# A change to a kernel

A Trainium2 kernel in raw Bass. Each change is traced through the code before it is run; then its result is given, and at the end why.

## The inputs

From the reference program:

~~~python
D_MODEL = 1024
BATCH = 1
SEQ = 512
DEPTH = 2
DEC_BATCH = 1
DEC_SEQ = 32
PAST_LEN = 256
CHUNK = 64
N_A_LAYERS = DEPTH // 2
N_B_LAYERS = DEPTH - N_A_LAYERS
CONV_CH = D_MODEL
CONV_WIDTH = 31
N_HEADS = 16
QK_NOPE = 64
QK_ROPE = 32
V_HEAD = 64
KV_LORA = 256
Q_LORA = 512
ROPE_THETA = 10000.0
QBLOCK = 128
NORM_EPS = 1e-6
ATTN_SCALE = 1.0 / math.sqrt(QK_NOPE + QK_ROPE)
kernel_name = 'yoco_conformer_conv_mla_stream_step'
_drawn_inputs = setup_inputs
def setup_inputs(seed: int = 0) -> dict:
    key = jax.random.key(seed)
    ks = jax.random.split(key, 24)
    f32 = jnp.float32
    nrm = lambda k, shape, fan: jax.random.normal(k, shape, f32) * (fan ** -0.5)
    gain = lambda k, shape: 1.0 + 0.05 * jax.random.normal(k, shape, f32)
    small = lambda k, shape: 0.02 * jax.random.normal(k, shape, f32)
    return {
        'x_prompt': jax.random.normal(ks[0], (BATCH, SEQ, D_MODEL), f32),
        'x_sample': jax.random.normal(ks[1], (DEC_BATCH, DEC_SEQ, D_MODEL), f32),
        'state_conv': jax.random.normal(ks[2], (N_A_LAYERS, DEC_BATCH, CONV_WIDTH - 1, CONV_CH), f32),
        'cache_kv_latent': jax.random.normal(ks[3], (DEC_BATCH, PAST_LEN, KV_LORA), f32),
        'cache_k_rope': jax.random.normal(ks[4], (DEC_BATCH, PAST_LEN, QK_ROPE), f32),
        'g_pre': gain(ks[5], (DEPTH, D_MODEL)),
        'g_post': gain(ks[6], (DEPTH, D_MODEL)),
        'w_a_in': nrm(ks[7], (N_A_LAYERS, D_MODEL, 3 * CONV_CH), D_MODEL),
        'w_a_dw': nrm(ks[8], (N_A_LAYERS, CONV_WIDTH, CONV_CH), CONV_WIDTH),
        'b_a_dw': small(ks[9], (N_A_LAYERS, CONV_CH)),
        'g_a_ln': gain(ks[10], (N_A_LAYERS, CONV_CH)),
        'b_a_ln': small(ks[11], (N_A_LAYERS, CONV_CH)),
        'w_a_out': nrm(ks[12], (N_A_LAYERS, CONV_CH, D_MODEL), CONV_CH),
        'g_kv_in': gain(ks[13], (D_MODEL,)),
        'w_kv_a': nrm(ks[14], (D_MODEL, KV_LORA + QK_ROPE), D_MODEL),
        'g_kv_a': gain(ks[15], (KV_LORA,)),
        'w_kv_b': nrm(ks[16], (KV_LORA, N_HEADS * (QK_NOPE + V_HEAD)), KV_LORA),
        'w_b_in': nrm(ks[17], (N_B_LAYERS, D_MODEL, Q_LORA + N_HEADS * V_HEAD), D_MODEL),
        'g_q_a': gain(ks[18], (N_B_LAYERS, Q_LORA)),
        'w_q_b': nrm(ks[19], (N_B_LAYERS, Q_LORA, N_HEADS * (QK_NOPE + QK_ROPE)), Q_LORA),
        'w_b_out': nrm(ks[20], (N_B_LAYERS, N_HEADS * V_HEAD, D_MODEL), N_HEADS * V_HEAD),
    }
def setup_inputs(seed=0):
    import zlib
    import numpy as np
    out = dict(_drawn_inputs(seed))
    spreads = {}
    factors = {}
    for name, (base, spread) in spreads.items():
        noise = np.random.default_rng([zlib.crc32(name.encode()), seed]).standard_normal(out[name].shape)
        drawn = base * np.exp(spread * noise) if base else spread * noise
        out[name] = __import__('jax').numpy.asarray(drawn.astype(out[name].dtype))
    for name, factor in factors.items():
        out[name] = (out[name] * factor).astype(out[name].dtype)
    return out
~~~

## The kernel

This version passes the check below. Parts that the changes do not touch are left out, as marked.

~~~python
from contextlib import ExitStack
import concourse.bass as bass
from concourse import mybir
F32 = mybir.dt.float32
F32R = mybir.dt.float32r
BF16 = mybir.dt.bfloat16
ALU = mybir.AluOpType
ACT = mybir.ActivationFunctionType
AX_X = mybir.AxisListType.X
P = 128
D = 1024
KD = D // P
# ... lines 13 to 25 left out
WIDTH = 31
# ... lines 27 to 35 left out
STAGES = 5
# ... lines 37 to 48 left out
U_AO = U_IN + 8 * KD
U_KV = U_AO + 2 * KD
U_Q = U_KV + KD
U_Z = U_Q + KD
U_G = U_Z + 2 * KD
GU = KQ + KL
U_BO = U_G + NG * GU
# ... lines 56 to 122 left out
V_DW = 32
V_BDW = V_DW + 8 * WIDTH
V_GLN, V_BLN, V_KVIN = V_BDW + 8, V_BDW + 16, V_BDW + 24
V_KVA = V_KVIN + 8
V_QA = V_KVA + 2
NVEC = V_QA + 4
def unit_cols(u):
    if u < U_AO:
        return 384
    if U_KV <= u < U_Q:
        return 320
    if U_G <= u < U_BO and (u - U_G) % GU < KQ:
        return 384
    return 512
def unit_gain(u):
    if U_KV <= u < U_Q:
        return V_KVIN + (u - U_KV)
    if U_Q <= u < U_G:
        return V_PRE1 + (u - U_Q) % KD
    return None
def build(nc, x_t, state_t, ckv_t, ckr_t, w_in, w_ao, w_kv, w_bi, w_qb, w_kb, w_bo, vecs_d, cc_d, ss_d, krs_d,
          y_out, conv_out, c_out, kr_out):
    ctx = ExitStack()
    with ctx:
        def sem(name):
            return ctx.enter_context(nc.semaphore(name))
# ... lines 149 to 157 left out
        stage = keep("stage", [P, STAGES, 512])
# ... lines 159 to 161 left out
        vecs = keep("vecs", [P, NVEC])
        ones = keep("ones", [P, P])
        warm = keep("warm", [1, 1])
        mean_b = keep("mean_b", [P, T])
        rstd_b = keep("rstd_b", [P, T])
        var_b = keep("var_b", [P, T])
        negmax = keep("negmax", [P, 2, 2])
        rowmax = keep("rowmax", [P, 2, 2])
        rowsum = keep("rowsum", [P, 2, 2])
        rinv = keep("rinv", [P, 2, 2])
        sq = keep("sq", [P, 4, HB], F32, "right")
        left, (act_hi, act_lo, rtop_hi, rtop_lo) = region(
            "left", ("act_hi", [P, KD, T], F32R), ("act_lo", [P, KD, T], F32R),
            ("rtop_hi", [P, 8, 512], F32R), ("rtop_lo", [P, 8, 512], F32R))
        right, (y, v, sig, prod, part, ysums, state) = region(
            "right", ("y", [P, KD, T], F32), ("v", [P, 2, VCOLS], F32), ("sig", [P, T], F32),
            ("prod", [P, PRODS, CCOLS], F32), ("part", [P, 2, CCOLS], F32),
            ("ysums", [P, 2, T], F32), ("state", [P, KD, HIST], F32))
        right.close()
        qn_hi = keep("qn_hi", [P, KQ, T], F32R, "right")
        qn_lo = keep("qn_lo", [P, KQ, T], F32R, "right")
        c_hi = keep("c_hi", [P, KL, KEYS], F32R, "right")
        c_lo = keep("c_lo", [P, KL, KEYS], F32R, "right")
        right, (qa, cf, kr_ps) = region("right", ("qa", [P, KQ, T], F32), ("cf", [P, KL, KEYS], F32),
                                        ("kr_ps", [2 * ROPE, HB], F32))
        right.close()
        left.close()
        left, (kT, probs, qT, vt, ident) = region(
            "left", ("kT", [P, 2 * GH, KEYS], F32), ("probs", [P, 2, 2, 512], F32),
            ("qT", [P, 2 * GH, T], F32), ("vt", [P, 2 * KT, GH * VH], F32),
            ("ident", [P, P], F32))
        right, (pT, rope_a, rope_r) = region(
            "right", ("pT", [P, 2, 512], F32), ("rope_a", [P, 2, HB], F32), ("rope_r", [P, 2, T], F32))
        right.close()
        left.close()
        right, (fsq,) = region("right", ("fsq", [P, NB, 6, HB], F32))
        right.close()
        left, (o_hi, btop_hi, o_lo, btop_lo) = region(
            "left", ("o_hi", [P, KD, T], F32R), ("btop_hi", [P, 8, 512], F32R),
            ("o_lo", [P, KD, T], F32R), ("btop_lo", [P, 8, 512], F32R))
        left.close()
        diags = [cc[:, P * i:P * i + P] for i in range(4)] + [kr[:, P * i:P * i + P] for i in range(6)] + [
            ss[:, P * i:P * i + P] for i in range(3)]
        eye = mean_b[:, 0:P]
        ps = ctx.enter_context(nc.psum_tensor("ps", [P, 8, 512], F32))
        flat = ps[:].rearrange("p b n -> p (b n)")
        acc = [flat[:, 4 * 512 + CCOLS * i:4 * 512 + CCOLS * i + CCOLS] for i in range(2)]
        x_in = [sem(f"x_in{i}") for i in range(4)]
        vecs_in, tables_in, state_in = sem("vecs_in"), sem("tables_in"), sem("state_in")
        cache_in, c_stored = sem("cache_in"), sem("c_stored")
        stage_in = [sem(f"stage_in{i}") for i in range(STAGES)]
        conv_out_done, rope_moved, krows_in, outs_done = (
            sem("conv_out_done"), sem("rope_moved"), sem("krows_in"), sem("outs_done"))
        hi_done = sem("hi_done")
        xsq_done, uhi_done = sem("xsq_done"), sem("uhi_done")
        sqrt_done = sem("sqrt_done")
        sig_done, z_evac, prod_done, ysq_done, gate_done = (
            sem("sig_done"), sem("z_evac"), sem("prod_done"), sem("ysq_done"), sem("gate_done"))
        state_put, fold_done = sem("state_put"), sem("fold_done")
        diag_done = sem("diag_done")
        ln_silu, yz_hi, msq_done = sem("ln_silu"), sem("yz_hi"), sem("msq_done")
        o_evac, osq_done, hsq_done, xn_hi = sem("o_evac"), sem("osq_done"), sem("hsq_done"), sem("xn_hi")
        p_evac, psq_done, c_hi_done, qn_hi_done = sem("p_evac"), sem("psq_done"), sem("c_hi_done"), sem("qn_hi_done")
        g_evac_act, exp_done, pt_evac_act = sem("g_evac_act"), sem("exp_done"), sem("pt_evac_act")
# ... lines 226 to 232 stand in the diff
        h_done, xn_full, xn_lo_dve = sem("h_done"), sem("xn_full"), sem("xn_lo_dve")
        xsum_done, xsum1_done = sem("xsum_done"), sem("xsum1_done")
        osum_done, hsum_done, qsum_done, fsum_done = sem("osum_done"), sem("hsum_done"), sem("qsum_done"), sem("fsum_done")
        kr_done, c_full, qn_full = sem("kr_done"), sem("c_full"), sem("qn_full")
        g_evac_dve, rope_done, max_done, prob_done, pt_evac_dve, att_done = (
            sem("g_evac_dve"), sem("rope_done"), sem("max_done"), sem("prob_done"), sem("pt_evac_dve"), sem("att_done"))
        oo_lo, y_done = sem("oo_lo"), sem("y_done")
        pool_self, y_done_pool = sem("pool_self"), sem("y_done_pool")
        mask_set = sem("mask_set")
        pool_set, lo_done, v_done, padd_done = sem("pool_set"), sem("lo_done"), sem("v_done"), sem("padd_done")
        yz_lo, xn_lo, c_lo_done, qn_lo_done = sem("yz_lo"), sem("xn_lo"), sem("c_lo_done"), sem("qn_lo_done")
        xstat_done, mt_done, ystat_done, ymean_done, o_done, ostat_done, hstat_done = (
            sem("xstat_done"), sem("mt_done"), sem("ystat_done"), sem("ymean_done"), sem("o_done"), sem("ostat_done"), sem("hstat_done"))
        ptap_done = sem("ptap_done")
        p_done, pstat_done, g_done = sem("p_done"), sem("pstat_done"), sem("g_done")
        scores_done, pt_done, pv_done, f_done, fstat_done = (
            sem("scores_done"), sem("pt_done"), sem("pv_done"), sem("f_done"), sem("fstat_done"))
        def blk(b):
            return slice(b * HB, (b + 1) * HB)
        def pair(b0):
            return ps[:, b0:b0 + 2, 0:HB]
        def joined(q):
            return flat[:, 1024 * q + 512 - HB:1024 * q + 512 + HB]
        def half_of(q, b):
            return ps[:, 2 * q + b, 512 - HB:512] if b == 0 else ps[:, 2 * q + b, 0:HB]
        def silu_out(n):
            b, k = divmod(n, KD)
            return ps[:, SILU_BANKS[b][k % 2], 0:HB]
        def two(ap):
            return ap.rearrange("p (b t) -> p b t", b=NB)
        def slot(u):
            n = unit_cols(u)
            if u >= U_G:
                m = u - U_G
                if m < NG * GU + KD:
                    return rlow_hi[:, m % 8, 0:n], rlow_lo[:, m % 8, 0:n]
                return btop_hi[:, m % 8, 0:n], btop_lo[:, m % 8, 0:n]
            s = u % RING
            if s < 8:
                return rlow_hi[:, s, 0:n], rlow_lo[:, s, 0:n]
            return rtop_hi[:, s - 8, 0:n], rtop_lo[:, s - 8, 0:n]
        def wait_slot(act, u):
            if u < RING:
                return
            if u < U_KV:
                act.wait_ge(mt_done, 3 * (u // 8 - 1))
            elif u < U_Q:
                act.wait_ge(o_done, 12)
            elif u < U_Z:
                act.wait_ge(o_done, 16)
            elif u < U_Z + KD:
                act.wait_ge(p_done, TASKS3.index(("kv", 2, 1)) + 1)
            elif u < U_G:
                act.wait_ge(p_done, TASKS3.index(("q", 3, 1)) + 1)
            elif u < U_G + 8:
                act.wait_ge(p_done, TASKS3.index(("z", 3, 1)) + 1)
            elif u < U_BO + KD:
                g, i = divmod(u - U_G - 8, GU)
                act.wait_ge(g_done, NTASK * g + (QTASKS if i < KQ else NTASK))
            else:
                act.wait_ge(pv_done, NITEM)
        def unit_src(u):
            n = unit_cols(u)
            for first, src in ((U_BO, w_bo), (U_Q, None), (U_KV, w_kv), (U_AO, w_ao), (U_IN, w_in)):
                if u >= first:
                    break
            if src is not None:
                return src[u - first]
            if u < U_G:
# ... lines 302 to 318 stand in the diff
            nc.gpsimd.tensor_tensor(l, stage[:, u % STAGES, 0:unit_cols(u)], h.bitcast(F32),
                                    ALU.subtract).then_inc(lo_done, 1)
        def ready(pe, u):
            pe.wait_ge(lo_done, u + 1)
        def mm3(out, w, xh, xl, start, stop):
            wh, wl = w
            nc.tensor.matmul(out, wh, xh, start=start, stop=False)
            nc.tensor.matmul(out, wh, xl, start=False, stop=False)
            return nc.tensor.matmul(out, wl, xh, start=False, stop=stop)
        def cols(w, c, n=P):
            return w[0][:, c:c + n], w[1][:, c:c + n]
        block = ctx.enter_context(nc.Block())
        @block.sync
        def _(sp):
            def load(u):
                if u >= STAGES:
                    sp.wait_ge(lo_done, u - STAGES + 1)
                sp.dma_start(stage[:, u % STAGES, 0:unit_cols(u)], unit_src(u)).then_inc(stage_in[u % STAGES], 16)
            for i in range(4):
                b, k = i // 2, KD // 2 * (i % 2)
                sp.dma_start(xT[:, k:k + KD // 2, blk(b)], x_t[:, k:k + KD // 2, blk(b)]).then_inc(x_in[i], 16)
                if i == 2:
                    for u in range(2):
                        load(u)
            sp.dma_start(vecs[:], vecs_d).then_inc(vecs_in, 16)
            for u in range(2, 8):
                load(u)
            sp.dma_start(state[:], state_t).then_inc(state_in, 16)
            for j in range(KD):
                for u in range(8 * (j + 1), 8 * (j + 2)):
                    load(u)
                sp.wait_ge(v_done, j + 1)
                sp.dma_start(conv_out[:, j, 0:HIST], v[:, j % 2, SEQ:SEQ + HIST]).then_inc(conv_out_done, 16)
                sp.dma_start(conv_out[:, j, HIST:2 * HIST], v[:, j % 2, VCOLS - HIST:VCOLS]).then_inc(conv_out_done, 16)
            for u in range(U_AO + KD, U_KV):
                load(u)
            sp.wait_ge(ptap_done, 1)
            sp.dma_start(cc[:], cc_d).then_inc(tables_in, 16)
            sp.dma_start(ss[:], ss_d).then_inc(tables_in, 16)
            sp.dma_start(kr[ROPE:2 * ROPE, 0:T], krs_d).then_inc(tables_in, 16)
            sp.dma_start(kr[2 * ROPE:3 * ROPE, T:KEYS], ckr_t).then_inc(cache_in, 16)
            for u in range(U_KV, U_KV + 4):
                load(u)
            sp.wait_ge(yz_lo, 2 * KD)
            sp.dma_start(cf[:, :, T:KEYS], ckv_t).then_inc(cache_in, 16)
            for u in range(U_KV + 4, U_G + GU):
                load(u)
            sp.wait_ge(c_full, KL)
            sp.dma_start(c_out, cf[:, :, 0:T]).then_inc(c_stored, 16)
            sp.wait_ge(kr_done, 2)
            sp.dma_start(kr_out, kr[2 * ROPE:3 * ROPE, 0:T]).then_inc(outs_done, 16)
            for u in range(U_G + GU, U_G + 2 * GU):
                load(u)
            sp.wait_ge(p_done, len(TASKS3))
            sp.wait_ge(mask_set, 6)
            for h in range(2 * GH):
                sp.dma_start(kT[2 * ROPE:QK, h, :], kr[2 * ROPE:QK, :]).then_inc(krows_in, 16)
                sp.dma_start(qT[3 * ROPE:QK, h, :], kr[0:MROWS, 0:T]).then_inc(krows_in, 16)
            for g in range(NG):
                sp.wait_ge(rope_done, 2 * (g + 1))
                for i in range(GH):
                    h = GH * (g % 2) + i
                    for half in range(2):
                        sp.dma_start(qT[NOPE + 16 * half:NOPE + 16 * half + 16, h, :],
                                     rope_r[64 * half + 16 * i:64 * half + 16 * i + 16, g % 2, :]).then_inc(rope_moved, 16)
                if g:
                    first = U_G + GU * (g + 1)
                    for u in range(first, first + GU if g + 1 < NG else UNITS):
                        load(u)
            for n in range(2 * KD):
# ... lines 389 to 399 left out
        def _(act):
# ... lines 401 to 408 left out
            def sqrt_of(n, b=None):
                s = slice(0, T) if b is None else blk(b)
# ... lines 411 to 414 left out
            hi(act, 0)
            hi(act, 1)
# ... lines 417 to 421 left out
            hi(act, 2)
            hi(act, 3)
            for n in range(2 * KD):
                b, k = divmod(n, KD)
                act.wait_ge(u_full, n + 1)
                nc.scalar.activation(act_hi[:, k, blk(b)], ps[:, 6 + n % 2, 0:HB], ACT.Copy).then_inc(uhi_done, 1)
                if n < 4:
                    hi(act, 4 + n)
                if n >= KD:
                    hi(act, n)
# ... lines 432 to 439 left out
            def tap_product(j, i):
# ... lines 441 to 446 left out
                nc.scalar.activation(prod[:, i % PRODS, :], v[:, j % 2, w:w + CCOLS], ACT.Copy,
                                     scale=vecs[:, V_DW + WIDTH * j + w:V_DW + WIDTH * j + w + 1]).then_inc(prod_done, 1)
            def evac_z(j):
                act.wait_ge(mt_done, 3 * j + 3)
                nc.scalar.activation(zs[:, j, :], joined((3 * j + 2) % 2), ACT.Copy).then_inc(z_evac, 1)
# ... lines 452 to 454 left out
            for j in range(KD + 1):
# ... lines 456 to 461 left out
                def units(*which):
                    for i in which:
                        if 0 < j < KD - 1:
                            hi(act, nxt + i)
# ... lines 466 to 470 left out
                if j < KD:
                    if j >= 2:
                        act.wait_ge(y_ready, j - 1)
                    nc.scalar.activation(v[:, j % 2, HIST + SEQ:2 * HIST + SEQ], state[:, j, :], ACT.Copy).then_inc(state_put, 1)
# ... lines 475 to 498 left out
                if j == KD - 3:
                    act.wait_ge(pool_set, 2)
                    for i in range(PE_TAPS):
                        col = V_DW + WIDTH * (KD - 1) + LAST_DVE_TAPS + i
                        nc.scalar.activation(diags[i], eye, ACT.Copy, scale=vecs[:, col:col + 1]).then_inc(diag_done, 1)
                if 1 < j < KD - 1:
                    evac_z(j)
            for i in range(4):
                hi(act, U_AO + i)
            load_table(ACT.Sqrt)
            for i in range(4, KD - 1):
                hi(act, U_AO + i)
# ... lines 511 to 514 left out
            def mean_square(b):
                act.wait_ge(ymean_done, b + 1)
                nc.scalar.activation(rstd_b[:, blk(b)], ps[:, YMEAN[b], 0:HB], ACT.Square, scale=1.0 / D).then_inc(msq_done, 1)
            mean_square(0)
            hi(act, U_AO + KD - 1)
            evac_z(KD - 1)
            mean_square(1)
            def evac_o(n):
# ... lines 523 to 525 left out
                nc.scalar.activation(zs[:, m, blk(b)], ps[:, n % 4, 0:HB], ACT.Copy).then_inc(o_evac, 1)
            def split_yz(n):
                b, k = divmod(n, KD)
                act.wait_ge(yz_full, n + 1)
                nc.scalar.activation(act_hi[:, k, blk(b)], y[:, k, blk(b)], ACT.Copy).then_inc(yz_hi, 1)
            for b in range(NB):
                act.wait_ge(var_done, N_LN + b + 1)
                nc.scalar.activation(var_b[:, blk(b)], ps[:, YSQ[b], 0:HB], ACT.Sqrt).then_inc(sqrt_done, 1)
                if b == 0:
                    for i in range(AO_EARLY - 1):
                        hi(act, U_AO + KD + i)
            load_table(ACT.Silu)
            hi(act, U_AO + KD + AO_EARLY - 1)
            for n in range(2 * KD):
# ... lines 540 to 543 left out
                nc.scalar.activation(silu_out(n), y[:, k, blk(b)], ACT.Silu, bias=vecs[:, V_BLN + k:V_BLN + k + 1],
                                     scale=vecs[:, V_GLN + k:V_GLN + k + 1]).then_inc(ln_silu, 1)
# ... lines 546 to 550 left out
                if n in AO_AFTER:
                    hi(act, U_AO + KD + AO_EARLY + AO_AFTER.index(n))
# ... lines 553 to 559 left out
            def xn_split(n):
                b, m = divmod(n, KD)
                act.wait_ge(xn_full, n + 1)
                nc.scalar.activation(act_hi[:, m, blk(b)], zs[:, m, blk(b)], ACT.Copy).then_inc(xn_hi, 1)
            def evac_p(p):
# ... lines 565 to 569 left out
                elif kind == "q":
                    nc.scalar.activation(y[:, KL + m, blk(b)], src, ACT.Square).then_inc(psq_done, 1)
                    nc.scalar.activation(qa[:, m, blk(b)], src, ACT.Copy).then_inc(p_evac, 1)
                elif m < KL:
                    nc.scalar.activation(y[:, m, blk(b)], src, ACT.Square).then_inc(psq_done, 1)
                    nc.scalar.activation(cf[:, m, blk(b)], src, ACT.Copy).then_inc(p_evac, 1)
                else:
                    if b:
                        act.wait_ge(kr_done, 1)
                    nc.scalar.activation(kr_ps[:], ps[0:2 * ROPE, p % 4, 0:HB], ACT.Copy).then_inc(p_evac, 1)
# ... lines 580 to 587 left out
            for u in range(U_KV, U_KV + 5):
                hi(act, u)
            sqrt_of(N_H[0], 0)
            evac_o(12)
            for u in range(U_KV + 5, U_KV + 7):
                hi(act, u)
# ... lines 594 to 596 left out
            hi(act, U_KV + 7)
            evac_o(14)
            evac_o(15)
            for u in range(U_Q, U_Q + 4):
                hi(act, u)
            sqrt_of(N_O[1], 1)
            evac_p(0)
            for u in range(U_Q + 4, U_Q + 6):
                hi(act, u)
            evac_p(1)
            for i in range(2):
                hsquare(KD + 2 * i)
                hsquare(KD + 2 * i + 1)
                hi(act, U_Q + 6 + i)
# ... lines 611 to 623 left out
            for k in range(KL):
                nc.scalar.activation(c_hi[:, k, T:KEYS], cf[:, k, T:KEYS], ACT.Copy).then_inc(c_hi_done, 1)
            for p in range(6, 10):
                evac_p(p)
            for p in range(10, ZTASK):
                for i in range(2):
                    hi(act, U_Z + 2 * (p - 10) + i)
# ... lines 631 to 633 left out
            for p in range(ZTASK, len(TASKS3)):
                evac_p(p)
                i = p - ZTASK
                if i < KD // 2:
                    hi(act, U_Z + KD + 2 * i)
                    hi(act, U_Z + KD + 2 * i + 1)
                if i >= KD:
                    hi(act, U_G + i - KD)
                if C_AT <= i < C_AT + KL:
                    k = i - C_AT
                    act.wait_ge(c_full, k + 1)
                    nc.scalar.activation(c_hi[:, k, 0:T], cf[:, k, 0:T], ACT.Copy).then_inc(c_hi_done, 1)
                if Q_AT <= i < Q_AT + KQ:
                    k = i - Q_AT
                    act.wait_ge(qn_full, k + 1)
                    nc.scalar.activation(qn_hi[:, k, :], qa[:, k, :], ACT.Copy).then_inc(qn_hi_done, 1)
            def gevac(n):
# ... lines 651 to 657 left out
                if kind == "nope":
                    for e in range(2):
                        last = nc.scalar.activation(qT[0:NOPE, slot0 + e, blk(half)], ps[64 * e:64 * e + 64, bank, 0:HB], ACT.Copy)
                elif kind == "k":
                    for e in range(2):
                        last = nc.scalar.activation(kT[0:NOPE, slot0 + e, 400 * half:400 * half + 400],
                                                    ps[64 * e:64 * e + 64, bank, 0:400], ACT.Copy)
                else:
                    rows = min(P, KEYS - P * m)
                    last = nc.scalar.activation(vt[0:rows, KT * (g % 2) + m, :], ps[0:rows, bank, 0:GH * VH], ACT.Copy)
# ... lines 668 to 670 left out
            for u in range(U_G + KD, U_G + KD + 2):
                hi(act, u)
            def exps(i):
# ... lines 674 to 678 left out
                for e in range(heads):
                    last = nc.scalar.activation(probs[:, i % 2, e, 0:n], ps[:, 2 * (i % 2) + e, 0:n], ACT.Exp,
                                                bias=negmax[:, i % 2, e:e + 1], scale=SCALE,
                                                accum_out=rowsum[:, i % 2, e:e + 1])
                last.then_inc(exp_done, 1)
            def pt_evac(i):
# ... lines 685 to 687 left out
                nc.scalar.activation(pT[:, 0, 0:n], ps[:, 4, 0:n], ACT.Copy).then_inc(pt_evac_act, 1)
            for i in range(STEPS):
# ... lines 690 to 699 left out
                for k in O_EARLY_AT.get(i, ()):
                    nc.scalar.activation(o_hi[:, k, blk(0)], zs[:, k, blk(0)], ACT.Copy).then_inc(oe_hi, 1)
                for u in AHEAD.get(i, ()):
                    hi(act, U_G + u)
            def oo_split(n):
                b, k = O_LATE[n]
                nc.scalar.activation(o_hi[:, k, blk(b)], zs[:, k, blk(b)], ACT.Copy).then_inc(oo_hi, 1)
            def evac_f(n):
# ... lines 708 to 712 left out
                if n < F_EVACS:
                    nc.scalar.activation(zs[:, m, blk(b)], ps[:, f_bank(n), 0:HB], ACT.Copy,
                                         scale=vecs[:, V_POST1 + m:V_POST1 + m + 1]).then_inc(f_evac, 1)
# ... lines 716 to 718 left out
            for i in range(KD):
                hi(act, U_BO + KD + i)
# ... lines 721 to 726 left out
        def _(dve):
# ... lines 728 to 739 left out
            def variance(n, src, count, b=None):
                s = slice(0, T) if b is None else blk(b)
                dst = var_b[:, s] if b is not None else two(var_b[:])
                nc.vector.tensor_scalar(dst, src, 1.0 / count, EPS, ALU.mult, ALU.add).then_inc(var_done, 1)
# ... lines 744 to 747 left out
            def inverse(n, dst=None, b=None):
                s = slice(0, T) if b is None else blk(b)
                dve.wait_ge(sqrt_done, n + 1)
                nc.vector.reciprocal(dst[:, s] if dst is not None else stat(n), var_b[:, s]).then_inc(rstd_done, 1)
# ... lines 752 to 758 left out
            def u_split(n):
                b, k = divmod(n, KD)
                dve.wait_ge(uhi_done, n + 1)
                nc.vector.tensor_tensor(act_lo[:, k, blk(b)], ps[:, 6 + n % 2, 0:HB], act_hi[:, k, blk(b)].bitcast(F32),
                                        ALU.subtract).then_inc(u_lo, 1)
            dve.wait_ge(vecs_in, 16)
            for n in range(2 * KD):
# ... lines 766 to 773 left out
                nc.vector.scalar_tensor_tensor(out=ps[:, 6 + n % 2, 0:HB], in0=xT[:, k, blk(b)],
                                               scalar=vecs[:, V_PRE0 + k:V_PRE0 + k + 1],
                                               in1=stat(N_IN + b), op0=ALU.mult, op1=ALU.mult).then_inc(u_full, 1)
# ... lines 777 to 779 left out
            def glu(j):
# ... lines 781 to 786 left out
                nc.vector.tensor_tensor(v[:, j % 2, HIST:HIST + SEQ], a[:, 0:SEQ], sig[:, 0:SEQ], ALU.mult)
                nc.vector.tensor_tensor(v[:, j % 2, 2 * HIST + SEQ:VCOLS], a[:, SEQ:T], sig[:, SEQ:T],
                                        ALU.mult).then_inc(v_done, 1)
# ... lines 790 to 794 left out
            for j in range(KD):
# ... lines 796 to 801 left out
                for w in range(taps):
# ... lines 803 to 806 left out
                    tap = vecs[:, V_DW + WIDTH * j + w:V_DW + WIDTH * j + w + 1]
                    if w == 0:
                        ins = nc.vector.tensor_scalar(dst, src, tap, vecs[:, V_BDW + j:V_BDW + j + 1], ALU.mult, ALU.add)
                    elif w == 1:
                        ins = nc.vector.tensor_scalar(dst, src, tap, None, ALU.mult)
                    else:
                        dve.wait_ge(tap_done, taps_issued - 1)
                        ins = nc.vector.scalar_tensor_tensor(out=dst, in0=src, scalar=tap, in1=dst,
                                                             op0=ALU.mult, op1=ALU.add)
# ... lines 816 to 835 left out
            def moments(b):
                sums = ps[:, YSQ[b], 0:HB]
                dve.wait_ge(msq_done, b + 1)
                dve.wait_ge(ystat_done, b + 1)
                n = link(nc.vector.scalar_tensor_tensor(out=sums, in0=sums, scalar=1.0 / D, in1=rstd_b[:, blk(b)],
                                                        op0=ALU.mult, op1=ALU.subtract))
                dve.wait_ge(dve_self, n)
                nc.vector.tensor_scalar(sums, sums, 0.0, EPS, ALU.max, ALU.add).then_inc(var_done, 1)
            def centre(n):
                b, k = divmod(n, KD)
                return link(nc.vector.scalar_tensor_tensor(out=y[:, k, blk(b)], in0=ps[:, YMEAN[b], 0:HB], scalar=-1.0 / D,
                                                           in1=y[:, k, blk(b)], op0=ALU.mult, op1=ALU.add))
            def gate(n):
                b, k = divmod(n, KD)
                dve.wait_ge(ln_silu, n + 1)
                dve.wait_ge(gate_done, k + 1)
                nc.vector.tensor_tensor(y[:, k, blk(b)], silu_out(n), zs[:, k, blk(b)], ALU.mult).then_inc(yz_full, 1)
            moments(0)
            moments(1)
            inverse(N_LN, None, 0)
            centred = centre(0)
            for n in range(2 * KD):
                b, k = divmod(n, KD)
                following = centre(n + 1) if n + 1 < 2 * KD else 0
                if n == KD:
                    dve.wait_ge(ln_norm, KD)
                    inverse(N_LN + 1, None, 1)
                dve.wait_ge(dve_self, centred)
                nc.vector.tensor_tensor(y[:, k, blk(b)], y[:, k, blk(b)], stat(N_LN + b), ALU.mult).then_inc(ln_norm, 1)
                centred = following
                if n >= 1:
                    gate(n - 1)
            gate(2 * KD - 1)
            def residual(b, gain, evacuated, count, done, between=None):
                def scale(m):
                    dve.wait_ge(evacuated, count)
                    if m >= 3:
                        dve.wait_ge(done, KD * b + m - 2)
                    return link(nc.vector.scalar_tensor_tensor(
                        out=ps[:, RES_BANKS[b][m % 3], 0:HB], in0=zs[:, m, blk(b)], scalar=vecs[:, gain + m:gain + m + 1],
                        in1=stat(N_O[b]), op0=ALU.mult, op1=ALU.mult))
                scaled_at = scale(0)
                for m in range(KD):
                    following = scale(m + 1) if m + 1 < KD else 0
                    dve.wait_ge(dve_self, scaled_at)
                    nc.vector.tensor_tensor(xT[:, m, blk(b)], ps[:, RES_BANKS[b][m % 3], 0:HB], xT[:, m, blk(b)], ALU.add).then_inc(done, 1)
                    scaled_at = following
                    if between is not None:
                        between(m)
            def rotate_keys(b):
                dve.wait_ge(p_evac, TASKS3.index(("kv", 2, b)) + 1)
                if b == 0:
                    dve.wait_ge(tables_in, 48)
                dst = kr[2 * ROPE:3 * ROPE, blk(b)]
                tmp = var_b[2 * ROPE:3 * ROPE, blk(b)]
                nc.vector.tensor_tensor(dst, kr_ps[0:ROPE, :], cc[0:ROPE, blk(b)], ALU.mult)
                n = link(nc.vector.tensor_tensor(tmp, kr_ps[ROPE:2 * ROPE, :], kr[ROPE:2 * ROPE, blk(b)], ALU.mult))
                dve.wait_ge(dve_self, n)
                nc.vector.tensor_tensor(dst, dst, tmp, ALU.add).then_inc(kr_done, 1)
            def ofold(b, i):
                fold(y[:, 0:2, blk(b)], y[:, 2 * i:2 * i + 2, blk(b)], osq_done, KD * b + 2 * i + 2, osum_done,
                     3 * b + i - 1 if i > 1 else 0)
            def hfold(b, i):
                fold(y[:, 0:2, blk(b)], y[:, 2 * i:2 * i + 2, blk(b)], hsq_done, KD * b + 2 * i + 2, hsum_done,
                     3 * b + i - 1 if i > 1 else 0)
            def xn_rest_dve(n):
                b, m = divmod(n, KD)
# ... lines 903 to 910 stand in the diff
                dve.wait_ge(ostat_done, b + 1)
                variance(N_O[b], ps[:, 4 + b, 0:HB], D, b)
                inverse(N_O[b], None, b)
                def between(m, b=b):
                    if m == 5:
# ... lines 916 to 968 stand in the diff
                nc.vector.scalar_tensor_tensor(out=cf[:, k, 0:T], in0=cf[:, k, 0:T], scalar=vecs[:, V_KVA + k:V_KVA + k + 1],
# ... lines 970 to 977 stand in the diff
            def gevac(n):
                g, i = divmod(n, NTASK)
                kind, m, half, eng = GTASKS[i]
                if eng != "dve":
                    return
                bank = task_bank(n)
                dve.wait_ge(g_done, n + 1)
                if kind == "rope":
                    src = ps[:, bank, 0:HB]
                    if g >= 2 and half == 0:
                        dve.wait_ge(rope_moved, 128 * (g - 1))
                    if g or half:
                        dve.wait_ge(rope_done, 2 * g + half)
                    nc.vector.tensor_tensor(rope_a[:, 0, :], src, cc[:, blk(half)], ALU.mult)
                    nc.vector.tensor_tensor(rope_a[0:64, 1, :], src[64:128], ss[64:128, blk(half)], ALU.mult)
                    at = link(nc.vector.tensor_tensor(rope_a[64:128, 1, :], src[0:64], ss[0:64, blk(half)], ALU.mult))
                    dve.wait_ge(dve_self, at)
                    nc.vector.tensor_tensor(rope_r[:, g % 2, blk(half)], rope_a[:, 0, :], rope_a[:, 1, :],
                                            ALU.add).then_inc(rope_done, 1)
                    dve.wait_ge(rope_done, 2 * g + half + 1)
                    dve.sem_inc(g_evac_dve, 1)
                    return
                if kind == "k":
                    slot0 = GH * (g % 2) + 2 * m
                    for e in range(2):
                        last = nc.vector.tensor_copy(kT[0:NOPE, slot0 + e, 400 * half:400 * half + 400],
                                                     ps[64 * e:64 * e + 64, bank, 0:400])
                else:
                    rows = min(P, KEYS - P * m)
                    last = nc.vector.tensor_copy(vt[0:rows, KT * (g % 2) + m, :], ps[0:rows, bank, 0:GH * VH])
                last.then_inc(g_evac_dve, 1)
            def maxima(i):
                s = item(i)[1]
                n, heads = (P * (s % 4 + 1), 2) if s < 8 else (SKEYS, 1)
                for e in range(heads):
                    dve.wait_ge(scores_done, 2 * i + (e + 1 if heads == 2 else 2))
                    at = link(nc.vector.reduce_max(rowmax[:, i % 2, e:e + 1], ps[:, 2 * (i % 2) + e, 0:n], axis=AX_X))
                if i >= 2:
                    dve.wait_ge(exp_done, i - 1)
                dve.wait_ge(dve_self, at)
                nc.vector.tensor_scalar(negmax[:, i % 2, 0:heads], rowmax[:, i % 2, 0:heads], -SCALE, None,
                                        ALU.mult).then_inc(max_done, 1)
            def pt_evac(i):
                s = item(i)[1]
                dve.wait_ge(pt_done, i + 1)
                if i >= ACT_PT:
                    n = P * (s % 4 + 1) if s < 8 else 2 * P
                    nc.vector.tensor_copy(pT[:, 0, 0:n], ps[:, 4, 0:n])
                if s < 8:
                    n = P * (s % 4 + 1)
                    nc.vector.tensor_copy(pT[:, 1, 0:n], ps[:, 5, 0:n]).then_inc(pt_evac_dve, 1)
                else:
                    nc.vector.tensor_copy(pT[0:SKEYS - 2 * P, 1, 0:P], ps[0:SKEYS - 2 * P, 5, 0:P]).then_inc(pt_evac_dve, 1)
            def normalise(i):
                s = item(i)[1]
                n, heads = (P * (s % 4 + 1), 2) if s < 8 else (SKEYS, 1)
                dve.wait_ge(exp_done, i + 1)
                at = link(nc.vector.reciprocal(rinv[:, i % 2, 0:heads], rowsum[:, i % 2, 0:heads]))
                dve.wait_ge(dve_self, at)
                for e in range(heads):
                    last = nc.vector.tensor_scalar(probs[:, i % 2, e, 0:n], probs[:, i % 2, e, 0:n],
                                                   rinv[:, i % 2, e:e + 1], None, ALU.mult)
                last.then_inc(prob_done, 1)
            def gated(i):
                g, s = item(i)
                dve.wait_ge(pv_done, i + 1)
                if s < 8:
                    m, q = 2 * g + s // 4, P * (s % 4)
                    nc.vector.tensor_tensor(zs[:, m, q:q + P], ps[:, out_bank(i), 0:P], zs[:, m, q:q + P], ALU.mult).then_inc(att_done, 1)
                else:
                    dst = zs[:, 2 * g:2 * g + 2, SEQ:T]
                    nc.vector.tensor_tensor(dst, ps[:, out_bank(i), 0:2 * DEC].rearrange("p (m q) -> p m q", m=2), dst,
                                            ALU.mult).then_inc(att_done, 1)
# ... lines 1051 to 1068 left out
            for n, (b, k) in enumerate(O_LATE):
                dve.wait_ge(oo_hi, n + 1)
                nc.vector.tensor_tensor(o_lo[:, k, blk(b)], zs[:, k, blk(b)], o_hi[:, k, blk(b)].bitcast(F32),
                                        ALU.subtract).then_inc(oo_lo, 1)
            for b, more, count in ((0, 2, 4), (1, 2, 8), (0, 4, 10), (0, 2, 12)):
                fold(fsq[:, b, 0:2, :], fsq[:, b, more:more + 2, :], fsq_done, count, fsum_done, {10: 1, 12: 3}.get(count, 0))
            for b in range(NB):
# ... lines 1076 to 1080 left out
                def scale(i, b=b, tiles=tiles):
                    m = tiles[i]
                    rstd = rstd_b[:, blk(b)]
                    if b and m >= 4:
                        dve.wait_ge(fsq_done, 2 * KD)
                        out = ps[:, m - 4, 0:HB]
                        return out, link(nc.vector.scalar_tensor_tensor(
                            out=out, in0=out, scalar=vecs[:, V_POST1 + m:V_POST1 + m + 1], in1=rstd,
                            op0=ALU.mult, op1=ALU.mult))
# ... lines 1090 to 1092 left out
                    return out, link(nc.vector.tensor_tensor(out, zs[:, m, blk(b)], rstd, ALU.mult))
                following = scale(0)
                for i, m in enumerate(tiles):
                    part_of, at = following
                    if i + 1 < len(tiles):
                        following = scale(i + 1)
# ... lines 1099 to 1101 left out
        def _(pool):
# ... lines 1103 to 1179 left out
            def rest(full, half, low, n, done, got):
                pool.wait_ge(got, n)
                nc.gpsimd.tensor_tensor(low, full, half.bitcast(F32), ALU.subtract).then_inc(done, 1)
# ... lines 1183 to 1192 left out
            for u in range(U_KV, U_KV + 7):
# ... lines 1194 to 1196 left out
            for u in range(U_KV + 7, U_Z):
# ... lines 1198 to 1216 left out
            for u in range(U_Z, U_Z + KD):
                lo(pool, u)
            for i in range(2 * KD):
                if i < KD // 2:
                    lo(pool, U_Z + KD + 2 * i)
                    lo(pool, U_Z + KD + 2 * i + 1)
                if i >= KD:
                    lo(pool, U_G + i - KD)
# ... lines 1225 to 1235 left out
            for u in range(U_G + KD, UNITS):
# ... lines 1237 to 1239 left out
            for b in range(NB):
# ... lines 1241 to 1244 left out
                for i, m in enumerate(tiles):
                    nc.gpsimd.tensor_tensor(zs[:, m, blk(b)], zs[:, m, blk(b)], rstd_b[:, blk(b)],
                                            ALU.mult).then_inc(pool_self, 1)
# ... lines 1248 to 1256 left out
        def _(pe):
            def sums(bank, src, k, done=None):
                ins = nc.tensor.matmul(ps[:, bank, 0:HB], ones[:], src, start=k == 0, stop=k == KD - 1)
                if done is not None:
# ... lines 1261 to 1277 left out
            for j in range(KD):
                if j == 0:
                    for b in range(NB):
                        for k in range(KD):
# ... lines 1282 to 1286 left out
                            for t in range(2):
                                last = mm3(half_of(t, b), cols(slot(k), P * t), act_hi[:, k, blk(b)],
# ... lines 1289 to 1291 left out
                for i in range(2 if j == 0 else 0, 3):
# ... lines 1293 to 1301 left out
                    for k in range(KD):
                        if i == 0:
                            ready(pe, 8 * j + k)
                        w = cols(slot(8 * j + k), P * i)
# ... lines 1306 to 1322 left out
            def product(bank, units, m, b, kts, stats=None, fresh=None):
                for k in kts:
                    if m == 0 and b == 0:
                        ready(pe, units + k)
                    if fresh is not None:
                        fresh(k)
                    last = mm3(ps[:, bank, 0:HB], cols(slot(units + k), P * m), act_hi[:, k, blk(b)],
                               act_lo[:, k, blk(b)], k == 0, k == KD - 1)
                    if stats is not None and k == KD // 2 - 1:
# ... lines 1332 to 1368 left out
            for p, (kind, m, b) in enumerate(TASKS3):
# ... lines 1370 to 1373 left out
                units, col = {"kv": (U_KV, m), "q": (U_Q, m), "z": (U_Z + 8 * (m // 4), m % 4)}[kind]
                if kind == "kv" and m == KL:
                    for k in range(KD):
                        last = mm3(ps[0:2 * ROPE, p % 4, 0:HB], cols(slot(U_KV + k), LORA, 2 * ROPE),
# ... lines 1378 to 1389 left out
            def gtask(n):
# ... lines 1391 to 1397 left out
                base = U_G + GU * g
# ... lines 1399 to 1406 left out
                if kind in ("rope", "nope"):
                    for k in range(KQ):
                        last = mm3(ps[:, bank, 0:HB], cols(slot(base + k), P * m), qn_hi[:, k, blk(half)],
                                   qn_lo[:, k, blk(half)], k == 0, k == KQ - 1)
                elif kind == "k":
                    keys = slice(400 * half, 400 * half + 400)
                    for k in range(KL):
                        last = mm3(ps[:, bank, 0:400], cols(slot(base + KQ + k), P * m), c_hi[:, k, keys],
                                   c_lo[:, k, keys], k == 0, k == KL - 1)
                else:
                    rows = min(P, KEYS - P * m)
                    keys = slice(P * m, P * m + rows)
                    for k in range(KL):
                        wh, wl = cols(slot(base + KQ + k), GH * NOPE, GH * VH)
# ... lines 1421 to 1495 left out
            def fproduct(n, kts):
                m, b = FTASKS[n]
                for k in kts:
                    if n in FSTAT_SLOTS and k == KD // 2:
                        fstat1(FSTAT_SLOTS[n])
                    last = mm3(ps[:, f_bank(n), 0:HB], cols(slot(U_BO + 8 * (m // 4) + k), P * (m % 4)), o_hi[:, k, blk(b)],
# ... lines 1502 to 1619 left out
~~~

## The check

Each version is built for the chip and then run in the instruction-level simulator with its race detector on. The run must end, and the outputs must be finite and agree with the reference within bounds. A version can fail by a data race, a semaphore race, a deadlock, NaN or inf, wrong values, a read of memory that it has not written, or a refusal by the build. The simulator fills memory that was never written with NaN and refuses most reads of bytes that still belong to an earlier tile.

## Change 1, to the kernel above

~~~diff
--- before.py
+++ after.py
@@ -226,7 +226,6 @@
         oe_hi, oe_lo = sem("oe_hi"), sem("oe_lo")
         oo_hi, f_evac, fsq_done = sem("oo_hi"), sem("f_evac"), sem("fsq_done")
         const_set, dve_self, var_done, rstd_done = sem("const_set"), sem("dve_self"), sem("var_done"), sem("rstd_done")
-        scaled = sem("scaled")
         u_full, u_lo = sem("u_full"), sem("u_lo")
         tap_done, y_ready = sem("tap_done"), sem("y_ready")
         ln_norm, yz_full = sem("ln_norm"), sem("yz_full")
@@ -302,22 +301,25 @@
                 return w_bi[u - U_Q]
             g, i = divmod(u - U_G, GU)
             return w_qb[g * KQ + i] if i < KQ else w_kb[g * KL + i - KQ]
-        def scale_unit(dve, u):
-            raw = stage[:, u % STAGES, 0:unit_cols(u)]
+        def hi(act, u):
             gain = unit_gain(u)
-            dve.wait_ge(stage_in[u % STAGES], 16 * (u // STAGES + 1))
-            nc.vector.tensor_scalar(raw, raw, vecs[:, gain:gain + 1], None, ALU.mult).then_inc(scaled, 1)
-        def hi(act, u):
             act.wait_ge(stage_in[u % STAGES], 16 * (u // STAGES + 1))
             wait_slot(act, u)
-            if unit_gain(u) is not None:
-                act.wait_ge(scaled, u - U_KV + 1)
-            nc.scalar.activation(slot(u)[0], stage[:, u % STAGES, 0:unit_cols(u)], ACT.Copy).then_inc(hi_done, 1)
+            raw = stage[:, u % STAGES, 0:unit_cols(u)]
+            if gain is None:
+                nc.scalar.activation(slot(u)[0], raw, ACT.Copy).then_inc(hi_done, 1)
+            else:
+                nc.scalar.activation(slot(u)[0], raw, ACT.Copy, scale=vecs[:, gain:gain + 1]).then_inc(hi_done, 1)
         def lo(pool, u):
+            gain = unit_gain(u)
             pool.wait_ge(hi_done, u + 1)
             h, l = slot(u)
-            nc.gpsimd.tensor_tensor(l, stage[:, u % STAGES, 0:unit_cols(u)], h.bitcast(F32),
-                                    ALU.subtract).then_inc(lo_done, 1)
+            raw = stage[:, u % STAGES, 0:unit_cols(u)]
+            if gain is None:
+                nc.gpsimd.tensor_tensor(l, raw, h.bitcast(F32), ALU.subtract).then_inc(lo_done, 1)
+            else:
+                nc.gpsimd.scalar_tensor_tensor(out=l, in0=raw, scalar=vecs[:, gain:gain + 1], in1=h.bitcast(F32),
+                                               op0=ALU.mult, op1=ALU.subtract).then_inc(lo_done, 1)
         def ready(pe, u):
             pe.wait_ge(lo_done, u + 1)
         def mm3(out, w, xh, xl, start, stop):
@@ -903,8 +905,6 @@
                 dve.wait_ge(xn_hi, n + 1)
                 nc.vector.tensor_tensor(act_lo[:, m, blk(b)], zs[:, m, blk(b)], act_hi[:, m, blk(b)].bitcast(F32),
                                         ALU.subtract).then_inc(xn_lo_dve, 1)
-            for u in range(U_KV, U_KV + 5):
-                scale_unit(dve, u)
             for i in range(1, 4):
                 ofold(0, i)
             for b in range(NB):
@@ -916,53 +916,34 @@
                         hfold(b, 1)
                     if m == 7:
                         hfold(b, 2)
-                    if b and m < 4:
-                        scale_unit(dve, U_Q + 4 + m)
                 residual(b, V_POST0, o_evac, KD * (b + 1), h_done, between)
                 hfold(b, 3)
                 if b == 0:
                     ofold(1, 1)
                 dve.wait_ge(hstat_done, b + 1)
                 variance(N_H[b], ps[:, 6 + b, 0:HB], D, b)
-                if b == 0:
-                    scale_unit(dve, U_KV + 5)
-                    scale_unit(dve, U_KV + 6)
                 inverse(N_H[b], None, b)
                 dve.wait_ge(h_done, KD * (b + 1))
                 for m in range(KD):
                     nc.vector.tensor_tensor(zs[:, m, blk(b)], stat(N_H[b]), xT[:, m, blk(b)], ALU.mult).then_inc(xn_full, 1)
                     if m >= 2 and m % 2 == 0:
                         xn_rest_dve(KD * b + m - 1)
-                    if b == 0 and m == 1:
-                        scale_unit(dve, U_KV + 7)
                 xn_rest_dve(KD * b + KD - 1)
                 if b == 0:
                     ofold(1, 2)
                     ofold(1, 3)
-                    for u in range(U_Q, U_Q + 4):
-                        scale_unit(dve, u)
             def qfold(b):
                 fold(y[:, KL:KL + 2, blk(b)], y[:, KL + 2:KL + 4, blk(b)], psq_done,
                      (KL + KQ) * (b + 1), qsum_done)
             rotate_keys(0)
             qfold(0)
-            for u in range(U_Z, U_Z + 2):
-                scale_unit(dve, u)
             dve.wait_ge(rstd_done, N_H[1] + 1)
-            for u in range(U_Z + 2, U_Z + 5):
-                scale_unit(dve, u)
             rotate_keys(1)
-            for u in range(U_Z + 5, U_Z + KD):
-                scale_unit(dve, u)
             qfold(1)
-            for u in range(U_Z + KD, U_Z + KD + 4):
-                scale_unit(dve, u)
             dve.wait_ge(kr_done, 2)
             dve.wait_ge(pstat_done, 1)
             variance(N_KV, pair(4), LORA)
             inverse(N_KV, rstd_b)
-            for u in range(U_Z + KD + 4, U_Z + KD + 5):
-                scale_unit(dve, u)
             dve.wait_ge(pstat_done, 2)
             variance(N_Q, pair(6), QL)
             for k in range(KL):
@@ -970,8 +951,6 @@
                                                in1=rstd_b[:], op0=ALU.mult, op1=ALU.mult).then_inc(c_full, 1)
             dve.wait_ge(c_full, KL)
             inverse(N_Q, rstd_b)
-            for u in range(U_Z + KD + 5, U_G):
-                scale_unit(dve, u)
             for k in range(KQ):
                 nc.vector.scalar_tensor_tensor(out=qa[:, k, :], in0=qa[:, k, :], scalar=vecs[:, V_QA + k:V_QA + k + 1],
                                                in1=rstd_b[:], op0=ALU.mult, op1=ALU.mult).then_inc(qn_full, 1)
~~~

### Trace

1. The diff, hunk by hunk.
 - Hunk 1 drops the semaphore `scaled`.
 - Hunk 2 drops `scale_unit`. `hi` gains `scale=vecs[:, gain:gain + 1]` for gained units. `lo` becomes a Pool `scalar_tensor_tensor` of stage, vecs and the high half. It touches `stage`, `vecs`, `slot(u)`, `hi_done` and `lo_done`.
 - Hunk 3 drops five Vector calls for U_KV to U_KV+4.
 - Hunk 4 drops the calls in `between`, around `inverse(N_H)`, in the xn loop, before `rotate_keys`, and before and after `variance(N_KV)`.
 - Hunk 5 drops the calls between `inverse(N_Q, rstd_b)` and the `qa` scaling.

2. Values. Before, the stage held fl(raw·g), the high half was its F32R rounding and the low half was the difference. Now ACT computes Copy(g·raw) and writes it as F32R. Pool computes (raw·g) − hi, with `op0=ALU.mult, op1=ALU.subtract`, in0 first. The sign matches the old `stage - h`. The gain is applied once in each half, because stage now stays raw. First trip u=U_KV: gain V_KVIN+0. Middle trip u=U_Z+KD: V_PRE1+(u−U_Q)%8, and U_Z=U_Q+8, so k=0. Last trip u=U_G−1: offset 23, k=7. These are the columns the old function used. For u<U_KV and u≥U_G, `unit_gain` returns None and the old instructions stand.

3. Is Copy with a per-partition scale legal on ACT? The passing code does it in `tap_product` and in the `diags` loop. Output as F32R through Copy was already what `hi` did. Bias is not set, as before. The operand is [P,1] fp32, within NVEC columns.

4. Is the Pool instruction legal? All operands are in SBUF: `stage`, `vecs`, and `slot(u)` halves. No PSUM is involved, which is the operand the Trainium skill's GPSIMD page forbids to this engine. All start at partition 0 with 128 partitions, widths 320 or 512 on both inputs and output. The F32R output and bitcast input were in the old `tensor_tensor`. The skill does not list this opcode by name for Pool, nor exclude it, so a builder refusal remains a residual risk.

5. Are `vecs` bytes loaded before ACT and Pool read them? The writer is the DMA that increments `vecs_in`. Vector runs `dve.wait_ge(vecs_in, 16)` before its `u_full` increments. ACT waits `u_full, n + 1` for all n long before hi(U_KV), so ACT is behind the load. Pool waits `hi_done, u + 1`, which follows that ACT instruction. The chain is complete for both, and `vecs` is not rewritten in printed code.

6. Can a stage slot be overwritten early? Load u waits `lo_done, u - STAGES + 1`, that is, lo(u−5) finished. lo(u−5) waited for hi(u−5). Both stage readers are therefore done. Vector no longer writes the slot, so its write and the DMA's cannot meet. `stage_in` for u=U_KV is still awaited by hi itself at 16·(u//5+1).

7. Deadlock: `scaled` had one waiter, in `hi`, and both ends are gone. No printed line still names it. Vector loses waits only; ACT loses one. Counts of `hi_done` and `lo_done` remain one per unit, so `ready` and load thresholds hold.

8. What did the removed Vector waits order besides stage? A `stage_in` wait for u implied lo(u−5), hence ACT up to hi(u−5). The sensitive place is the `qa` scaling: `qfold(1)` waits `psq_done`, whose Square precedes the Copy into `qa`. The removed U_G−1 wait implied hi(U_G−6), issued after all q evacuations. Is the last `qa` Copy still ordered? `inverse(N_Q, rstd_b)` waits `sqrt_done, n + 1`. That Sqrt needs `var_done` from `variance(N_Q)`, which needs `pstat_done` 2 and so the last Square. In `evac_p` the Copy follows its Square immediately, so the Sqrt is behind the Copy in ACT's FIFO, and its completion covers it. Closed. For `cf`, `rotate_keys(1)` waits `p_evac` for ("kv",2,1); the ("kv",0..1) copies precede it if TASKS3 lists them first, and the N_KV Sqrt covers them by the same argument anyway.

9. Now `inverse(N_Q, rstd_b)` is directly followed by instructions reading `rstd_b` on Vector, where several scalings intervened before. The skill says the pipeline drain does not make such a read safe; a semaphore or an intervening op is needed. Is there a wait? `inverse` is printed to its reciprocal, and the next lines are left out, so a trailing wait on `rstd_done` is unseen. The printed code has equally adjacent uses elsewhere: `inverse(N_O[b], None, b)` is followed by `scale(0)` in `residual`, whose only wait is `o_evac`, and by `stat(N_O[b])`. `inverse(N_LN + 1, None, 1)` is followed by the multiply with `stat(N_LN + b)` after a wait on an older `dve_self`. Neither wait names the reciprocal, so a checker that demands one would already have rejected them unless it sits at the end of `inverse`. The removed scalings carried no semaphore on the reciprocal either. The new adjacency is of a kind already accepted; the deciding line is unseen, so some risk stays.

10. `inverse(N_KV)` reads `var_b` and `variance(N_Q)` writes it. The removed scaling waited only `stage_in`, which never covered the reciprocal, so no semaphore order is lost. `rotate_keys(1)` writing `var_b` keeps `rstd_done, N_H[1] + 1`; `variance(N_KV)` keeps `kr_done, 2`; rewriting `rstd_b` keeps `c_full, KL`.

11. What did ACT lose? hi(U_Q+3) used to wait for Vector to pass `ofold(1, 3)` before `evac_p(0)` overwrites y. That task needs products of all xn of block 0, which follow `hstat_done` 1 and thus the folds of block 0. `hsquare(KD+..)` needs `h_done` of block 1, after ostat 2 and the block-1 folds, assuming its unseen wait is on the residual it squares. `xn_split` waits `xn_full` by itself; the `kr_ps` rewrite waits `kr_done`.

12. Aliasing: `qn_hi` and `qn_lo` together lie where y did, 4·544·4·2 = 17408 bytes, y's size. They are written after `qn_full`, which follows `pstat_done` 2 and so the last fold and stat reads of y. This holds without the scalings.

13. Weighing: arithmetic, slots and counts agree, and removed waits are covered by remaining ones. The riskiest new accesses are the `rstd_b` read in step 9, matched by accepted adjacent uses, and Pool's `vecs` read, closed by `pool.wait_ge(hi_done, u + 1)`. A refusal of the Pool opcode is the leading alternative, then a race. The forecast is a pass.

Verdict before the run: it passes the check (chance of passing: 75 in 100).

### Result

The version was refused by the build.

~~~text
ValueError: I-3945: Engine Pool is invalid for TensorScalarPtr instruction. Must be DVE. A scalar_tensor_tensor runs only on the Vector engine (DVE), and the compiler refuses the program. Use nc.vector.scalar_tensor_tensor
  line 1591, in kernel: build(nc, *args)
  line 1080, in build: @block.gpsimd
  line 1173, in _: lo(pool, u)
  line 321, in lo: nc.gpsimd.scalar_tensor_tensor(out=l, in0=raw, scalar=vecs[:, gain:gain + 1], in1=h.bitcast(F32),
~~~

## Trying a fix

Step 4 left this refusal open without finding it. The build rejects `nc.gpsimd.scalar_tensor_tensor` at line 321 in `lo`, reached from the Pool block at line 1173: this instruction runs only on DVE. Hunk 2 introduced it for the units from `U_KV` to `U_G - 1`, whose stage slot now stays unscaled; no other printed Pool line uses it. Pool can keep its former `tensor_tensor` subtraction if the slot holds the product before `hi_done`. ACT can supply that in place, since `tap_product` already uses Copy with a per-partition scale. The second ACT read then needs its own completion wait. Returning the multiply to Vector would undo the change, and a pointer-scalar `tensor_scalar` on Pool may meet the same refusal.

~~~diff
--- before.py
+++ after.py
@@ -227,4 +227,5 @@
         oo_hi, f_evac, fsq_done = sem("oo_hi"), sem("f_evac"), sem("fsq_done")
         const_set, dve_self, var_done, rstd_done = sem("const_set"), sem("dve_self"), sem("var_done"), sem("rstd_done")
+        scaled = sem("scaled")
         u_full, u_lo = sem("u_full"), sem("u_lo")
         tap_done, y_ready = sem("tap_done"), sem("y_ready")
@@ -310,15 +311,12 @@
                 nc.scalar.activation(slot(u)[0], raw, ACT.Copy).then_inc(hi_done, 1)
             else:
-                nc.scalar.activation(slot(u)[0], raw, ACT.Copy, scale=vecs[:, gain:gain + 1]).then_inc(hi_done, 1)
+                nc.scalar.activation(raw, raw, ACT.Copy, scale=vecs[:, gain:gain + 1]).then_inc(scaled, 1)
+                act.wait_ge(scaled, u - U_KV + 1)
+                nc.scalar.activation(slot(u)[0], raw, ACT.Copy).then_inc(hi_done, 1)
         def lo(pool, u):
-            gain = unit_gain(u)
             pool.wait_ge(hi_done, u + 1)
             h, l = slot(u)
             raw = stage[:, u % STAGES, 0:unit_cols(u)]
-            if gain is None:
-                nc.gpsimd.tensor_tensor(l, raw, h.bitcast(F32), ALU.subtract).then_inc(lo_done, 1)
-            else:
-                nc.gpsimd.scalar_tensor_tensor(out=l, in0=raw, scalar=vecs[:, gain:gain + 1], in1=h.bitcast(F32),
-                                               op0=ALU.mult, op1=ALU.subtract).then_inc(lo_done, 1)
+            nc.gpsimd.tensor_tensor(l, raw, h.bitcast(F32), ALU.subtract).then_inc(lo_done, 1)
         def ready(pe, u):
             pe.wait_ge(lo_done, u + 1)
~~~

Pool returns to the accepted subtraction. The gained units are contiguous and `hi` takes them in order, so `scaled` reaches `u - U_KV + 1` exactly at its wait. `hi_done` then covers both ACT writes for Pool, and `lo_done` still guards the slot's reload. The semaphore count returns to its former value. The remaining risk is an ordering lost with the removed Vector calls, chiefly the `rstd_b` read after `inverse(N_Q, rstd_b)`, which likely has a wait in a left-out line. Chance of passing: 82 in 100.

The patched version passed the check.

The run confirms that the refusal is gone and that the outputs agree; the patched version was not run on a chip. The patch cures the fault for the check. It gives up the single-pass `hi`: each unit with a gain costs ACT a second instruction and a wait on `scaled`, and the stage is rewritten. The wait inside `inverse` remains a guess at left-out lines.

## Why change 1 failed

The rule is the compiler's, as its message states it, and no skill page is needed for it: the engine alone is refused, whatever memory the operands are in. Before the change, Vector scaled the stage in place, so Pool needed only the plain subtraction with its two tensor inputs, a form that the build accepted.

On a chip. The build refuses this version, so no program exists and nothing reaches a chip.

The trace in hindsight. Step 4 went wrong. It asked the right question, whether the Pool instruction is legal, but tested memory, start partition and width, then let "nor exclude it" stand and kept only a residual risk. The printed code gave a warning: every `scalar_tensor_tensor` printed in the kernel before the change is on `nc.vector`, and the printed Pool arithmetic is `nc.gpsimd.tensor_tensor`, so this call had no printed precedent on its engine. That absence does not prove the rule, which is the build's. Step 3, by contrast, did find its precedent in `tap_product`. Step 13 named the refusal as the leading alternative yet forecast a pass.

Step 9 named an unsettled risk, `inverse(N_Q, rstd_b)` directly before its readers. The patched version leaves that adjacency unchanged and passes. Step 2's arithmetic agrees with the code, but the Pool instruction that it describes was never executed.

To carry over. When a change gives Pool an instruction that the kernel issued only on Vector, check that the builder allows that opcode on Pool before tracing its operands; a `scalar_tensor_tensor` is accepted only on the Vector engine.
